# A change to a kernel

A Trainium2 kernel in Tile. Each change is traced through the code before it is run; then its result is given, and at the end why.

## The inputs

From the reference program:

~~~python
D_MODEL = 1024
BATCH = 1
SEQ = 256
DEPTH = 2
D_MIX = D_MODEL
SB_HEAD_DIM = 64
SB_HEADS = (D_MIX // 2) // SB_HEAD_DIM
SB_WIDTH = SB_HEADS * SB_HEAD_DIM
SB_BLOCK = 128
GLA_HEADS = 4
GLA_DV = (D_MIX // 2) // GLA_HEADS
GLA_DK = GLA_DV // 2
GLA_K_WIDTH = GLA_HEADS * GLA_DK
GLA_V_WIDTH = GLA_HEADS * GLA_DV
GLA_RANK = 16
GLA_GATE_NORM = 16.0
GLA_CHUNK = 64
D_IN_PROJ = 3 * SB_WIDTH + 2 * GLA_K_WIDTH + 2 * GLA_V_WIDTH + GLA_RANK
N_GROUPS = 4
EXPERTS_PER_GROUP = 8
TOP_K_IN_GROUP = 2
D_EXPERT = 256
N_MOD = 6
EPS = 1e-6
GRID_W = 64
ROPE_THETA = 10000.0
NEG_INF = -1e30
Q_BLOCK = 128
MLA_HEADS = 4
MLA_Q_RANK = 192
MLA_KV_RANK = 128
MLA_NOPE_DIM = 64
MLA_ROPE_DIM = 32
MLA_V_DIM = 64
DIFF_HEADS = 4
DIFF_QK_DIM = 32
DIFF_V_DIM = 64
SWA_Q_HEADS = 4
SWA_KV_HEADS = 2
SWA_GROUP = SWA_Q_HEADS // SWA_KV_HEADS
SWA_HEAD_DIM = 64
WINDOW = 128
SWA_BLOCK = 128
NA_HEADS = 4
NA_HEAD_DIM = 64
NA_ROWS_MAX = 8
NA_COLS = 16
D_FF = 4 * D_MODEL
def setup_inputs(seed=0):
    out = dict(first_inputs(seed))
    for name, value in second_inputs(seed + 1).items():
        if name != "x":
            out[name + "_2"] = value
    return out
def setup_inputs(seed=0):
    import zlib
    import numpy as np
    out = dict(_drawn_inputs(seed))
    spreads = {}
    factors = {'norm_mix': 2.989,
     'b_gk': 2.969,
     'q_gain': 8.0,
     'k_gain': 5.098,
     'gla_gain': 5.491,
     'b_router_grp': 24.198,
     'b_router_exp': 17.467,
     'mla_q_norm_g_2': 13.916,
     'diff_lambda_k1_2': 2.923,
     'diff_lambda_q2_2': 4.029,
     'diff_lambda_k2_2': 8.0,
     'diff_subln_g_2': 8.728,
     'swa_sinks_2': 8.0,
     'norm_ffn': 5.751,
     'mla_kv_norm_g_2': 3.412,
     'na_rpb_2': 4.207,
     'out_g_mla_2': 6.679,
     'out_g_swa_2': 5.666,
     'out_g_na_2': 6.193,
     'norm2_g_2': 3.384}
    for name, (base, spread) in spreads.items():
        noise = np.random.default_rng([zlib.crc32(name.encode()), seed]).standard_normal(out[name].shape)
        drawn = base * np.exp(spread * noise) if base else spread * noise
        out[name] = __import__('jax').numpy.asarray(drawn.astype(out[name].dtype))
    for name, factor in factors.items():
        out[name] = (out[name] * factor).astype(out[name].dtype)
    return out
~~~

## The kernel

This version passes the check below. Parts that the changes do not touch are left out, as marked.

~~~python
import itertools
import math
from contextlib import ExitStack
import numpy as np
import concourse.bass as bass
from concourse import mybir
F32 = mybir.dt.float32
F32R = mybir.dt.float32r
I32 = mybir.dt.int32
AF = mybir.ActivationFunctionType
ALU = mybir.AluOpType
AX = mybir.AxisListType
PSUM = bass.MemoryType.PSUM
P = 128
S = 256
D = 1024
KT = D // P
EPS = 1e-6
CAP = 32
NEG = -1e30
STICK = (1,) * 18
# ... lines 22 to 28 stand in the diff
    for name, n in (
        ("ident", 128), ("tri16", 128), ("strict", 128), ("ones", 128), ("iota", 32), ("desc4", 4), ("desc8", 8),
        ("lrb", 1), ("end", 0),
        ("c64", 128), ("s64", 128), ("c32", 64), ("s32", 64), ("swa", 256), ("end2", 0),
        ("ntri", 128), ("nones", 128), ("negm", 128),
        ("rows", 128),
    ):
        CST[name] = (col, n)
# ... lines 37 to 52 left out
class Kern:
# ... lines 54 to 57 left out
        self.wp = pool("wp", NSTREAM)
        self.n = 0
        self.pin = False
    def name(self, s):
        self.n += 1
        return f"{s}_{self.n}"
# ... lines 64 to 66 left out
    def ps(self, tag="tr"):
        return self.pp.tile([P, 512], F32, tag="p_" + tag, name=self.name("p_" + tag), bufs=self.nb[tag])
    def pd(self):
        return self.ps("d")
    def tl(self, pool, shape, tag, dt=F32, bufs=None):
        kw = {} if bufs is None else {"bufs": bufs}
        return pool.tile(shape, dt, tag=tag, name=self.name(tag), **kw)
    def c(self, name):
        a, n = CST[name]
        if a >= CST_1:
            return self.cst2[:, a - CST_1 : a - CST_1 + n]
        return self.cst[:, a : a + n]
# ... lines 79 to 84 left out
    def mm(self, out, lhsT, rhs, start, stop, skip=False):
        self.keep(self.nc.tensor.matmul(out, lhsT, rhs, start=start, stop=stop, skip_group_check=skip))
    def tr(self, out, in_, n=P):
        self.keep(self.nc.tensor.transpose(out, in_, self.c("ident")[:n, :n]))
# ... lines 89 to 91 left out
    def all(self, gen):
        for _ in gen:
            pass
        return self.got
    def plan(self, items):
        self.items, self.sent, self.ready, self.held = items, 0, [], {}
        self.free = [self.wp] * NSTREAM
    def more(self, pool):
        self.wx = pool
        self.free += [pool] * NMORE
    def pump(self):
        while self.sent < len(self.items) and self.free:
            key, src, shape = self.items[self.sent]
# ... lines 105 to 116 left out
    def next(self, key):
        self.pump()
        got, w, pool = self.ready.pop(0)
        assert got == key, (got, key)
        self.held[id(w)] = (w, pool)
        return w
# ... lines 123 to 125 left out
    def rstd(self, ss, n, div, pool, rows=P):
# ... lines 127 to 138 left out
    def x_sq(self, t, h, pool, bufs=None):
# ... lines 140 to 156 left out
    def products(self, o, w, act, ks, first, last, n, base=0):
        step = self.sw // 512
        for k0 in ks[::step]:
            wh, wl = self.split(w[:, k0 - base : k0 - base + step, :])
            for kk in range(step):
                k = k0 + kk
                for t in range(2):
                    ts = slice(t * P, (t + 1) * P)
                    hi, lo = (a(k, ts) if callable(a) else a[:, k, ts] for a in act)
                    self.mm(o[t][:, :n], hi, wh[:, kk, :], k == first, False)
                    self.mm(o[t][:, :n], hi, wl[:, kk, :], False, False)
                    self.mm(o[t][:, :n], lo, wh[:, kk, :], False, k == last)
    def dense_tok(self, key, act, n, tag="d"):
        o = [self.ps(tag), self.ps(tag)]
        step = self.sw // 512
        for k in range(0, KT, step):
            if k % 4 == 0:
                w = self.next(key)
# ... lines 175 to 177 left out
            if k + step < KT:
                yield
        self.got = o
        yield
    def dense_feat(self, key, act, tag="d"):
# ... lines 183 to 185 left out
        for half in range(2):
            w = self.next(key)
# ... lines 188 to 206 left out
    def hilo_ps(self, hi, lo, ps, gain=None):
# ... lines 208 to 216 left out
    def setup(self):
# ... lines 218 to 225 left out
        self.x = self.tl(self.cp, [P, 2, D], "x")
# ... lines 227 to 235 left out
        nc.vector.tensor_scalar(e, e, 1.0, None, op0=ALU.add)
# ... lines 237 to 239 left out
        nc.vector.tensor_copy(self.crep, e[:, :].unsqueeze(2).to_broadcast([P, KT, 32]))
# ... lines 241 to 245 left out
        for l in range(2):
            nc.vector.tensor_scalar(self.qg8[:, l : l + 1], self.s(l, "qg"), 0.125, None, op0=ALU.mult)
    def small(self, l, queue):
        nc, d = self.nc, self.d
        self.lw = self.tl(self.fp, [P, KT, 32], "lw")
        queue.dma_start(self.lw, d["lr"][l])
        self.gk = self.tl(self.fp, [P, S], "gk")
# ... lines 253 to 259 stand in the diff
        ps = self.ps(tag)
        rows = self.tl(pool, [P, 512], "brow3" if b == 3 else "brow", bufs=1)
        if b == 1:
            nc.scalar.dma_start(rows[0:64, :], self.d["bg1"][l])
        if b == 3:
            nc.scalar.dma_start(rows, self.d["bg3"][l])
        for j in range(nt):
            w = self.next("a")
# ... lines 268 to 274 left out
            if j == nt - 1:
                if b == 1:
                    nc.vector.tensor_tensor(rows[0:64, :], ps[0:64, :], rows[0:64, :], op=ALU.add)
                    nc.scalar.copy(rows[64:128, :], ps[64:128, :])
                else:
                    u = self.tl(pool, [P, 512], "acc") if b == 3 else rows
                    nc.scalar.copy(u, ps)
            yield
        if b == 3:
            pick = self.tl(pool, [P, P], "rows")
            c0, n = CST["rows"]
            nc.scalar.dma_start(pick, self.d["cst"][:, c0 : c0 + n])
            nc.vector.tensor_tensor(rows, u, rows, op=ALU.add)
            self.gf = self.gate(rows, [slice(0, 64), slice(64, 128)], pick, self.tl(pool, [P, D], "gf"), "d")
        else:
# ... lines 290 to 292 left out
            for j in range(4):
                o, u = pt[:, j * n : (j + 1) * n], rows[:, j * P : (j + 1) * P]
                if full:
                    self.mm(o, u, pick, True, True, True)
                else:
                    self.mm(o, u, pick[:, 0::2], True, False, True)
                    self.mm(o, u, pick[:, 1::2], False, True, True)
            c0 = (0, 16, 32, 40, 0, 8)[b]
            mod = self.mod[l][:, c0 : c0 + 4 * n].rearrange("p (g j) -> p j g", j=4)
            pt = pt[:, : 4 * n].rearrange("p (j g) -> p j g", g=n)
            if b == 1:
# ... lines 304 to 310 stand in the diff
            pg = self.ps(tag)
            self.mm(pg, pick[rs, :], rows[rs, :], True, True)
            self.nc.scalar.copy(dst[:, h * 512 : (h + 1) * 512], pg)
        return dst
    def mod_cols(self, l, shift, scale, gain, pool):
        nc = self.nc
        A = self.tl(pool, [P, KT], "modA")
        nc.vector.scalar_tensor_tensor(A, self.mod[l][:, scale * 8 : scale * 8 + 8], 1.0, gain, op0=ALU.add, op1=ALU.mult)
        return A, self.mod[l][:, shift * 8 : shift * 8 + 8]
    def xn(self, pool, xn=None):
        r = self.x_rstd(pool)
        parts = []
        for i in range(4):
            cs = slice(i * S, (i + 1) * S)
            u = xn[:, :, cs] if xn is not None else self.tl(pool, [P, 2, S], "b2x", bufs=4)
# ... lines 326 to 329 left out
    def transposed(self, src, k0, tag="tr"):
        ps = self.ps(tag)
        for i in range(2):
            for t in range(2):
                self.tr(ps[:, i * S + t * P : i * S + (t + 1) * P], src[:, t, (k0 + i) * P : (k0 + i + 1) * P])
        return ps
    def modulated(self, xn, A, B, pool, act=None, f32=None, xT=None):
        nc = self.nc
        for k2 in range(KT // 2):
            ps = xT[k2] if xT else self.transposed(xn[k2], 0)
            for i in range(2):
                k = 2 * k2 + i
                src, a, b = ps[:, i * S : (i + 1) * S], A[:, k : k + 1], B[:, k : k + 1]
                if f32 is not None and k % 2:
                    nc.vector.tensor_scalar(f32[:, k, :], src, a, b, op0=ALU.mult, op1=ALU.add)
# ... lines 345 to 360 left out
    def mixer1(self, l):
        nc, tc = self.nc, self.tc
        with ExitStack() as es:
# ... lines 364 to 367 left out
            o1 = es.enter_context(tc.tile_pool(name=f"o1{l}", bufs=1))
            self.banks(es, d=2, z=3, o=1, tr=2)
            if l == 0:
                for t in range(2):
                    for h in range(2):
                        self.x_sq(t, h, wk)
                u = self.tl(wk, [P, 2, 512], "b4", bufs=1)[:, 0, 0:384]
                nc.sync.dma_start(u, self.d["cst"][:, CST_2 : CST_2 + 384])
# ... lines 376 to 382 stand in the diff
                for _ in self.ada(0, 0, o1, "o", "d"):
                    pass
            else:
                next(ada)
                next(ada)
            A, B = self.mod_cols(l, 0, 1, self.s(l, "nm"), o1)
            act = self.acts(ap)
            self.modulated(xn, A, B, wk, act, xT=xT)
            def tok(j):
                return self.dense_tok(f"i{j}", act, 512)
            def steps(gen, n):
                for _ in range(n):
                    next(gen)
            def qk():
                qn = self.tl(wk, [P, 2, 512], "b4", bufs=1)
                ss = self.tl(wk, [P, 16], "qk_ss")
                for t in range(2):
                    nc.scalar.copy(qn[:, t, :], self.got[t])
                for t in range(2):
                    sq = self.tl(wk, [P, 512], "b2")
                    nc.scalar.activation(sq, qn[:, t, :], AF.Square)
                    nc.vector.tensor_reduce(ss[:, t * 8 : t * 8 + 8], sq.rearrange("p (h e) -> p h e", e=64),
                                            axis=AX.X, op=ALU.add)
                r = self.rstd(ss, 16, 64, wk)
                u = qn.rearrange("p t (h e) -> p (t h) e", e=64)
                nc.vector.tensor_tensor(u, u, r.unsqueeze(2).to_broadcast([P, 16, 64]), op=ALU.mult)
                return qn
            def qk_T(j, qn):
                gain = self.qg8[:, l : l + 1] if j == 0 else self.s(l, "kg")
                for i in range(2):
                    ps = self.transposed(qn, 2 * i)
                    for pr in range(2):
                        nc.scalar.activation(qkT[2 * i + pr][:, j, :], ps[:, pr * S : (pr + 1) * S], AF.Copy, scale=gain)
            with tc.tile_pool(name=f"gp{l}", bufs=1) as gp:
                o = self.all(tok(4))
                steps(ada, 2 - 2 * l)
                gv = self.tl(gp, [P, 2, 512], "gv")
# ... lines 420 to 422 left out
                gqk = self.tl(gp, [P, 4, S], "gqk")
# ... lines 424 to 426 left out
                g = self.gla(l, gqk, gv, lrT, wk, gp, o1)
                steps(ada, 2)
                next(g)
                q = tok(0)
                steps(q, 3)
                next(g)
                steps(q, 5)
                qn = qk()
                steps(ada, 2)
                next(g)
                k = tok(1)
                steps(k, 1)
                next(g)
                steps(k, 3)
                next(g)
                qkT = [self.tl(wk, [P, 2, S], "b2x", bufs=4) for _ in range(4)]
                qk_T(0, qn)
                steps(k, 2)
                steps(ada, 2)
                steps(k, 2)
# ... lines 447 to 457 stand in the diff
            ms = [None] * 4
            act_of = lambda i: lambda k, ts: (ms[k][:, i, ts] if k < 4 else mg[i][:, k, ts])
            mix = [act_of(0), act_of(1)]
            ws, y = {}, []
            def out(h, ks):
                if len(y) == h:
                    y.append([self.ps("dz"[h]), self.ps("dz"[h])])
                for k in ks:
                    w = ws.get((h, k // 4))
                    if w is None:
                        w = ws[h, k // 4] = self.next("p")
                    self.products(y[h], w, mix, [k], 0, 3, 512, k - k % 4)
                    if k in (3, 7):
                        self.done(w)
# ... lines 472 to 489 stand in the diff
            for n in STICK:
                next(head, None)
                for _ in range(n):
                    next(fill)
            for _ in head:
                pass
            for _ in fill:
                pass
            def residual(h):
                hs = slice(h * 512, (h + 1) * 512)
                for t in range(2):
                    u = self.tl(wk, [P, 512], "b2")
                    nc.vector.tensor_tensor(u, y[h][t], self.gm[:, hs], op=ALU.mult)
                    nc.vector.tensor_tensor(self.x[:, t, hs], self.x[:, t, hs], u, op=ALU.add)
# ... lines 504 to 510 left out
    def stick(self, l, qkT, v, ms, wk, kp):
        nc = self.nc
        z_, sp_, w_, o_ = {}, {}, {}, {}
        def scores(h):
            hs = slice(64 * (h % 2), 64 * (h % 2) + 64)
            z = z_[h] = self.ps("z")
            q, k = qkT[h // 2][hs, 0, :], qkT[h // 2][hs, 1, :]
# ... lines 518 to 521 left out
            a = self.tl(kp, [P, 384], "s_a", bufs=3)
# ... lines 523 to 526 left out
            nc.vector.scalar_tensor_tensor(sp, z[:, :384], 0.0, a, op0=ALU.max, op1=ALU.add)
            sh = self.tl(kp, [P, 384], "s_r", F32R, bufs=3)
            nc.vector.tensor_copy(sh, sp)
            sl = self.tl(kp, [P, 384], "s_r", F32R, bufs=3)
            nc.vector.tensor_tensor(sl, sp, sh.bitcast(F32), op=ALU.subtract)
            sp_[h] = (sh, sl)
        def sums(h):
# ... lines 534 to 539 left out
            w = w_[h] = self.tl(kp, [P, 384], "s_a", bufs=3)
            nc.scalar.activation(w, z[:, :384], AF.Exp)
        def values(h):
            hs = slice(64 * (h % 2), 64 * (h % 2) + 64)
# ... lines 544 to 547 left out
            self.mm(o[hs, 0:S], v[:, 0, h * 64 : h * 64 + 64], w[:, 0:S], True, False, True)
            self.mm(o[hs, P:S], v[:, 1, h * 64 : h * 64 + 64], w[:, S:384], False, True, True)
# ... lines 550 to 553 left out
        for i in range(10):
            if i < 8:
                scores(i)
            yield
            if 0 < i < 9:
                sums(i - 1)
            yield
            if i > 1:
                values(i - 2)
    def low_rank(self, act, wk):
        nc = self.nc
        po = self.ps()
        for i, (kk, a) in enumerate((kk, a) for kk in range(2) for a in act):
            for g in range(4):
                k = 2 * g + kk
# ... lines 569 to 572 left out
    def gla(self, l, gqk, gv, lrT, wk, gp, o1):
# ... lines 574 to 577 left out
        lg = self.logsig(y, [P, 512], wk, "ls")
        yield
# ... lines 580 to 586 left out
        bl = self.tl(o1, [P, 8], "g_bl")
# ... lines 588 to 590 left out
        nc.vector.tensor_tensor(kd.rearrange("p (n c) -> p n c", c=64), bl.unsqueeze(2).to_broadcast([P, 8, 64]), b3,
# ... lines 592 to 599 left out
        nc.vector.tensor_tensor(flat(ki), flat(ki), enb, op=ALU.mult)
        dec = self.tl(o1, [P, 8], "g_dec")
        nc.scalar.activation(dec, bl, AF.Exp)
        yield
        pk = self.ps()
        for f in range(2):
            for t in range(2):
# ... lines 607 to 613 stand in the diff
                for t in range(2):
                    ts = slice(t * P, (t + 1) * P)
                    hs = slice(64 * par, 64 * par + 64)
                    self.mm(p[:, (f * 2 + t) * P : (f * 2 + t + 1) * P], ki[hs, f, ts], qd[hs, f, ts], True, True)
            nc.vector.tensor_copy(sc[:, par, :, :], p.rearrange("p (a b) -> p a b", b=P))
        scf = sc.rearrange("p a b c -> p (a b) c")
        nc.gpsimd.affine_select(scf, scf, pattern=[[0, 8], [1, P]], compare_op=ALU.is_ge, fill=0.0, base=0,
                                channel_multiplier=-1)
        nc.gpsimd.memset(scf[0:64, :, 64:P], 0.0)
        yield
# ... lines 624 to 631 left out
        st = self.tl(gp, [P, 3, 2, P], "g_st")
        nc.vector.tensor_copy(st[:, 0, :, :], kv[0][:, 0:S].rearrange("p (f e) -> p f e", e=P))
        for n, src in ((1, kv[1][:, 0:S]), (2, kv[0][:, S:512])):
            for f in range(2):
                nc.vector.scalar_tensor_tensor(st[:, n, f, :], st[:, n - 1, f, :], dec[:, f * 4 + n : f * 4 + n + 1],
                                               src[:, f * P : (f + 1) * P], op0=ALU.mult, op1=ALU.add)
        yield
        op = [self.ps("z"), self.ps("z")]
        for par in range(2):
            for f in range(2):
                h = 2 * f + par
                hs = slice(64 * par, 64 * par + 64)
                for t in range(2):
                    cs = slice((f * 2 + t) * P, (f * 2 + t + 1) * P)
                    self.mm(op[par][:, cs], sc[:, par, f * 2 + t, :], gv[:, t, h * P : (h + 1) * P], True, False, True)
                    for half in range(2):
                        n = 2 * t + half
# ... lines 649 to 655 stand in the diff
            nc.scalar.activation(sq, op[par], AF.Square)
            nc.vector.tensor_reduce(ss[:, par * 4 : par * 4 + 4], sq.rearrange("p (a b) -> p a b", b=P), axis=AX.X, op=ALU.add)
# ... lines 658 to 672 stand in the diff
            for par in range(2):
                for t in range(2):
                    self.tr(ps[:, par * S + t * P : par * S + (t + 1) * P], on[:, par, (2 * f + t) * P : (2 * f + t + 1) * P])
            ks = slice(4 + 2 * f, 6 + 2 * f)
            self.hilo_ps(mix[0][:, ks, :].rearrange("p a b -> p (a b)"),
                         mix[1][:, ks, :].rearrange("p a b -> p (a b)"), ps, self.s(l, "gg"))
    def first_max(self, src, shape, desc, pool, tag):
        nc = self.nc
        lead = shape[1:-1]
        up = lambda u: u.unsqueeze(len(shape) - 1).to_broadcast(shape)
        d = self.c(desc).unsqueeze(1)
        d = (d if len(lead) == 1 else d.unsqueeze(1)).to_broadcast(shape)
# ... lines 685 to 693 left out
    def moe(self, l):
        nc, tc = self.nc, self.tc
        with ExitStack() as es:
            self.pin = True
            big = es.enter_context(tc.tile_pool(name=f"mb{l}", bufs=1))
            wk = es.enter_context(tc.tile_pool(name=f"mw{l}", bufs=2))
            route = ExitStack()
            self.banks(route, d=4, tr=4)
            A, B = self.mod_cols(l, 3, 4, self.s(l, "nf"), big)
            gate = self.ada(l, 3, big, "d")
            more = self.ada(1, 5, big, "d") if l == 0 else iter(())
            pb = self.ps("d")
            for k in range(KT):
                self.mm(pb[0:1, 0:36], B[:, k : k + 1], self.rw[:, k, :], k == 0, k == KT - 1, True)
            bw = self.tl(big, [1, 36], "bw")
            nc.vector.tensor_copy(bw, pb[0:1, 0:36])
            next(gate)
            next(gate)
            self.mm(pb[:, 64:100], self.c("ones")[0:1, :], bw, True, True, True)
            lb = self.tl(big, [P, 36], "lb")
            nc.vector.tensor_tensor(lb, pb[:, 64:100], self.s(l, "rb"), op=ALU.add)
# ... lines 715 to 721 stand in the diff
                    k = 2 * k2 + i
                    src, a = ps[:, i * S : (i + 1) * S], A[:, k : k + 1]
                    if i:
                        nc.vector.tensor_scalar(hT[:, k, :], src, a, None, op0=ALU.mult)
                    else:
                        nc.scalar.activation(hT[:, k, :], src, AF.Copy, scale=a)
            next(more, None)
            next(more, None)
            pl = self.ps("d")
            for t in range(2):
                for k in range(KT):
                    self.mm(pl[:, t * 64 : t * 64 + 36], hT[:, k, t * P : (t + 1) * P], self.rw[:, k, :], k == 0, k == KT - 1, True)
            r = self.x_rstd(wk)
            xn = self.tl(big, [P, 2, D], "xn")
            lg = self.tl(big, [P, 2, 36], "lg")
            for t in range(2):
                nc.vector.scalar_tensor_tensor(lg[:, t, :], pl[:, t * 64 : t * 64 + 36], r[:, t : t + 1], lb, op0=ALU.mult, op1=ALU.add)
            if l:
                next(gate)
                next(gate)
            for _ in range(2):
                next(more, None)
# ... lines 744 to 746 left out
            m1, oh1 = self.first_max(el, E, "desc8", big, "f2")
            gmx, goh = self.first_max(gl, [P, 2, 4], "desc4", big, "f1")
            s2 = self.tl(big, E, "s2")
            nc.vector.scalar_tensor_tensor(s2, oh1, -3e38, el, op0=ALU.mult, op1=ALU.add)
            m2, oh2 = self.first_max(s2, E, "desc8", big, "f3")
            msk = self.tl(big, [P, 2, 32], "msk")
            m4 = msk.rearrange("p t (g e) -> p t g e", e=8)
            nc.vector.tensor_tensor(m4, oh1, oh2, op=ALU.add)
            nc.vector.tensor_tensor(m4, m4, goh.unsqueeze(3).to_broadcast(E), op=ALU.mult)
            pr = self.ps("d")
            self.mm(pr[:, 0:32], self.c("strict"), msk[:, 0, :], True, True)
            self.mm(pr[:, 32:64], self.c("ones"), msk[:, 0, :], True, False)
            self.mm(pr[:, 32:64], self.c("strict"), msk[:, 1, :], False, True)
            for t in range(2):
                for h in range(2):
                    hs = slice(h * 512, (h + 1) * 512)
                    nc.scalar.activation(xn[:, t, hs], self.x[:, t, hs], AF.Copy, scale=r[:, t : t + 1])
# ... lines 764 to 770 stand in the diff
                                            self.c("iota").unsqueeze(1).to_broadcast([P, 8, CAP]),
                                            rk[:, t, e0 : e0 + 8].unsqueeze(2).to_broadcast([P, 8, CAP]), op=ALU.is_equal)
            places(0)
            ge = self.tl(big, [P, 2, 4], "ge")
            nc.vector.tensor_tensor(ge, gl, gmx.unsqueeze(2).to_broadcast([P, 2, 4]), op=ALU.subtract)
            nc.scalar.activation(ge, ge, AF.Exp)
            gs = self.tl(big, [P, 2], "gs")
            nc.vector.tensor_reduce(gs, ge, axis=AX.X, op=ALU.add)
            e2 = self.tl(big, [P, 2, 4], "e2")
            nc.vector.tensor_tensor(e2, m2, m1, op=ALU.subtract)
            nc.scalar.activation(e2, e2, AF.Exp)
            dn = self.tl(big, [P, 2, 4], "dn")
            nc.vector.scalar_tensor_tensor(dn, e2, 1.0, gs.unsqueeze(2).to_broadcast([P, 2, 4]), op0=ALU.add, op1=ALU.mult)
# ... lines 784 to 786 left out
            comb = self.tl(big, [P, 2, 32], "comb")
            c4 = comb.rearrange("p t (g e) -> p t g e", e=8)
            nc.vector.tensor_tensor(c4, oh1, dn.unsqueeze(3).to_broadcast(E), op=ALU.mult)
            nc.vector.tensor_tensor(s2, oh2, e2.unsqueeze(3).to_broadcast(E), op=ALU.mult)
            nc.vector.tensor_tensor(c4, c4, s2, op=ALU.add)
            self.mm(pr[:, 64:96], self.c("ones"), msk[:, 0, :], True, False)
            self.mm(pr[:, 64:96], self.c("ones"), msk[:, 1, :], False, True)
            cnt = self.tl(big, [P, 1], "cnt")
            nc.vector.tensor_reduce(cnt, pr[:, 64:96], axis=AX.X, op=ALU.max)
            cnti = self.tl(big, [1, 1], "cnti", I32)
            nc.vector.tensor_copy(cnti, cnt[0:1, :])
            over = self.tl(big, [P, 2, 32], "over")
            nc.vector.scalar_tensor_tensor(over, rk, float(CAP) - 0.5, comb, op0=ALU.is_gt, op1=ALU.mult)
            if l == 0:
                self.small(1, nc.scalar)
            for _ in more:
                pass
            route.close()
            self.banks(es, y=4, g=1, d=3)
            def gather(q):
                xg = self.tl(wk, [P, KT, P], "xg")
                qs = slice(q * P, (q + 1) * P)
                for k4 in range(2):
                    ps = self.ps("d")
                    for i in range(4):
                        ks = slice((4 * k4 + i) * P, (4 * k4 + i + 1) * P)
                        for t in range(2):
                            self.mm(ps[:, i * P : (i + 1) * P], xn[:, t, ks], pm[:, t, qs], t == 0, t == 1)
                    for i in range(4):
                        k = 4 * k4 + i
                        src = ps[:, i * P : (i + 1) * P]
                        if i % 2:
                            nc.scalar.activation(xg[:, k, :], src, AF.Identity, scale=A[:, k : k + 1], bias=B[:, k : k + 1])
                        else:
                            nc.vector.tensor_scalar(xg[:, k, :], src, A[:, k : k + 1], B[:, k : k + 1], op0=ALU.mult, op1=ALU.add)
                return xg
            def weights(q):
                pc = self.tl(wk, [P, 2, P], "pc")
                for t in range(2):
                    nc.gpsimd.tensor_tensor(pc[:, t, :].rearrange("p (e r) -> p e r", r=CAP),
                                            pm[:, t, q * P : (q + 1) * P].rearrange("p (e r) -> p e r", r=CAP),
                                            comb[:, t, 4 * q : 4 * q + 4].unsqueeze(2).to_broadcast([P, 4, CAP]), op=ALU.mult)
                ps = self.ps("d")
                for t in range(2):
                    self.tr(ps[:, t * P : (t + 1) * P], pc[:, t, :])
# ... lines 832 to 834 left out
            y = [self.ps("y") for _ in range(4)]
            xg = gather(0)
            for _ in gate:
                pass
# ... lines 839 to 841 left out
            for q in range(8):
                pg = self.ps("g")
                for k in range(KT):
                    w = self.next("e")
                    for e in range(4):
                        self.mm(pg[32 * e : 32 * e + 32, :], xg[:, k, 32 * e : 32 * e + 32], w[:, e, :], k == 0, k == KT - 1)
                    self.done(w)
                if q < 7:
                    xg = gather(q + 1)
                pct = weights(q)
                sg = self.tl(wk, [P, 256], "e_s")
                nc.scalar.activation(sg, pg[:, 0:256], AF.Silu)
                if q == 7:
                    self.exp_ln()
                hh = self.tl(wk, [P, 256], "e_h")
                nc.vector.tensor_tensor(hh, sg, pg[:, 256:512], op=ALU.mult)
                pt = self.ps("d")
                for f in range(2):
                    self.tr(pt[:, f * P : (f + 1) * P], hh[:, f * P : (f + 1) * P])
                ht = self.tl(wk, [P, 2, P], "e_t")
                nc.vector.tensor_copy(ht, pt[:, :S].rearrange("p (a b) -> p a b", b=P))
                pd = [self.ps("d"), self.ps("d")]
                for f in range(2):
                    for h in range(2):
                        w = self.next("e")
                        for e in range(4):
                            self.mm(pd[h][32 * e : 32 * e + 32, :], ht[:, f, 32 * e : 32 * e + 32], w[:, e, :], f == 0, f == 1)
                        self.done(w)
                ys = self.tl(wk, [P, D], "e_y")
                for h in range(2):
                    hs = slice(h * 512, (h + 1) * 512)
                    nc.vector.tensor_tensor(ys[:, hs], pd[h], self.gf[:, hs], op=ALU.mult)
                for h in range(2):
                    for t in range(2):
                        self.mm(y[t * 2 + h], pct[:, t * P : (t + 1) * P], ys[:, h * 512 : (h + 1) * 512], q == 0, q == 7)
                if q == 3:
# ... lines 878 to 915 stand in the diff
                    ht = self.tl(wk, [P, 2, P], "e_t")
# ... lines 917 to 931 stand in the diff
        for k2 in range(KT // 2):
            ps = self.transposed(self.x, 2 * k2, tags[k2 % len(tags)])
            for i in range(2):
                k = 2 * k2 + i
                self.hilo_ps(hi[:, k, :], lo[:, k, :], ps[:, i * S : (i + 1) * S], self.s(l, gname, k))
        return hi, lo
    def rope(self, dst, src, heads, dim, t, wk):
# ... lines 939 to 943 left out
        for a, b in ((0, half), (half, 0)):
            nc.gpsimd.tensor_tensor(u[:, :, a : a + half], src[:, :, b : b + half],
                                    sin[:, a : a + half].unsqueeze(1).to_broadcast([P, heads, half]), op=ALU.mult)
        nc.vector.tensor_tensor(dst, src, cos.unsqueeze(1).to_broadcast([P, heads, dim]), op=ALU.mult)
        nc.vector.tensor_tensor(dst, dst, u, op=ALU.add)
    def softmax(self, src, scale, nm, sm, wk, sink=None):
# ... lines 950 to 958 left out
        for t in range(2):
            ts = slice(t * S, (t + 1) * S)
            nc.scalar.activation(p[:, ts], src[:, ts], AF.Exp, scale=scale, bias=nm[:, t : t + 1], accum_out=sm[:, t : t + 1])
        return p
    def scores(self, q, k):
        ps = self.ps("sc")
# ... lines 965 to 967 left out
    def probs_T(self, p, i, wk):
        nc = self.nc
        ps = self.ps()
        for kt in range(2):
            for t in range(2):
                self.tr(ps[:, kt * S + t * P : kt * S + (t + 1) * P], p[:, t * S + kt * P : t * S + (kt + 1) * P])
# ... lines 974 to 979 left out
    def apply_v(self, pT, v, c0, ov, h):
        for t in range(2):
            for kt in range(2):
                self.mm(ov[:, t * S + h * 64 : t * S + (h + 1) * 64], pT[:, kt * S + t * P : kt * S + (t + 1) * P],
                        v[:, kt, c0 : c0 + 64], kt == 0, kt == 1, True)
    def heads(self, t):
        return t.rearrange("p t h -> p (t h)").unsqueeze(2).to_broadcast([P, 8, 64])
    def to_mix(self, m, on, gains, mix):
        ps = self.transposed(on, 0)
        for i in range(2):
            self.hilo_ps(mix[0][:, 2 * m + i, :], mix[1][:, 2 * m + i, :], ps[:, i * S : (i + 1) * S], gains[i])
    def mixer_out(self, ov, sm, wk):
# ... lines 992 to 994 left out
        on = self.tl(wk, [P, 2, S], "on")
        nc.vector.tensor_tensor(on.rearrange("p t (h e) -> p (t h) e", e=64), ov.rearrange("p (a e) -> p a e", e=64),
# ... lines 997 to 999 left out
        for t in range(2):
            nc.scalar.activation(sq[:, t * S : (t + 1) * S], on[:, t, :], AF.Square, accum_out=ss[:, t : t + 1])
        r = self.rstd(ss, 2, 256, wk)
        for t in range(2):
            nc.scalar.activation(on[:, t, :], on[:, t, :], AF.Copy, scale=r[:, t : t + 1])
        return on
    def mixer2(self, l):
        nc, tc, d = self.nc, self.tc, self.d
        with ExitStack() as es:
# ... lines 1009 to 1012 left out
            o1 = es.enter_context(tc.tile_pool(name=f"oq{l}", bufs=1))
            self.banks(es, d=2, sc=3, tr=2, ov=1)
            self.cst2 = self.tl(o1, [P, CST_2 - CST_1], "cst2")
            nc.scalar.dma_start(self.cst2, d["cst"][:, CST_1:CST_2])
            mw = self.tl(o1, [P, 2048], "mw")[:, :1280]
            nc.scalar.dma_start(mw, d["mw"][l])
            stats = lambda n: (self.tl(o1, [P, 2, 4], n + "_n"), self.tl(o1, [P, 2, 4], n + "_s"))
            act = self.raw_acts(l, "n1", ap, "a", ("tr", "ov", "d", "d"))
# ... lines 1021 to 1025 left out
            A = self.tl(o1, [P, 2, 352], "mA")
# ... lines 1027 to 1043 left out
            pa, pb = self.ps("tr"), self.ps("ov")
# ... lines 1045 to 1059 left out
                pq = self.ps("sc")
                self.mm(pq[:, :384], cT[:, 0, ts], mw[:, 0:384], True, False)
                self.mm(pq[:, :384], cT[:64, 2, ts], mw[:64, 384:768], False, True)
                pk = self.ps(("tr", "ov")[t])
# ... lines 1064 to 1082 left out
                ps = self.ps(("tr", "sc", "ov", "sc")[j])
# ... lines 1084 to 1176 left out
            def diff_out(ov):
# ... lines 1178 to 1181 left out
                on = self.tl(wk, [P, 2, S], "on")
# ... lines 1183 to 1209 left out
            ps_, pT, ov, on = {}, {}, {}, {}
# ... lines 1211 to 1225 left out
                        ov[m] = self.ps("ov")
# ... lines 1227 to 1233 left out
            y1 = [self.ps("sc"), self.ps("sc")]
# ... lines 1235 to 1239 left out
            for h, (w, y) in enumerate(((self.w0, self.y0), (w1, y1))):
                self.products(y, w, mix, range(6, 8), 0, KT - 1, 512, 4)
                self.done(w)
                for t in range(2):
                    xs = self.x[:, t, h * 512 : (h + 1) * 512]
                    nc.vector.tensor_tensor(xs, y[t], xs, op=ALU.add)
                    self.x_sq(t, h, wk, 3)
            self.pin = False
    def ffn2(self, l):
        nc, tc = self.nc, self.tc
        with ExitStack() as es:
# ... lines 1251 to 1253 left out
            self.banks(es, y=4, d=2, tr=2)
# ... lines 1255 to 1258 left out
            y = [self.ps("y") for _ in range(4)]
            todo = []
            def down(c, u):
                for half in range(2):
                    w = self.next("d")
                    uh, ul = u[half]
                    for f in range(2):
# ... lines 1266 to 1268 left out
                        for t in range(2):
                            ts = slice(f * S + t * P, f * S + (t + 1) * P)
                            for h in range(2):
                                hs = slice(h * 512, (h + 1) * 512)
                                o = y[t * 2 + h]
                                self.mm(o, uh[:, ts], wh[:, 0, hs], first, False)
                                self.mm(o, uh[:, ts], wl[:, 0, hs], False, False)
                                self.mm(o, ul[:, ts], wh[:, 0, hs], False, last)
# ... lines 1277 to 1293 left out
            for h in range(2):
                for t in range(2):
                    xs = self.x[:, t, h * 512 : (h + 1) * 512]
                    nc.vector.scalar_tensor_tensor(xs, y[t * 2 + h], r2[:, t : t + 1], xs, op0=ALU.mult, op1=ALU.add)
                    self.x_sq(t, h, wk)
    def final(self):
        nc, tc = self.nc, self.tc
        with tc.tile_pool(name="fin", bufs=2) as wk:
            g = self.tl(wk, [P, D], "fg")
            nc.scalar.dma_start(g, self.d["fg"].to_broadcast([P, D]))
            r = self.x_rstd(wk)
            o = self.out.rearrange("(t p) f -> p t f", p=P)
            for t in range(2):
                y = self.tl(wk, [P, D], "fo")
# ... lines 1308 to 1311 left out
    def stream(self, d):
        items = []
        def add(key, src, shape):
            items.append((key, src.rearrange("p (a b) -> p a b", b=shape[1]) if len(shape) == 2 else src, shape))
        def ada(l, b):
            c0 = (0, 2048, 4096, 5120, 0, 1024)[b]
            if b < 2:
                return [("a", d["w_ada"][l, k * P : (k + 1) * P, c0 : c0 + 2048], (2048,)) for k in range(KT)]
            return [("a", d["w_ada"][l, j * 2 * P : (j + 1) * 2 * P, c0 : c0 + D].rearrange("(k p) n -> p k n", p=P), (2, D))
                    for j in range(4)]
        def halves(key, src, a):
            n = src.shape[1] // 2
            for h in range(2):
                add(key, src[:, h * n : (h + 1) * n], (a, n // a))
        for l in range(2):
            if l == 0:
                items += ada(0, 0)
            more = ada(l, 1) + ada(l, 2) + (ada(1, 4) if l == 0 else [])
            for j in ("mm" if l else "") + "4" + ("" if l else "mm") + "3mm0mm1mm25":
                if j == "m":
# ... lines 1332 to 1340 stand in the diff
                    halves("e", d["wmoe"][l, q, j], 4)
        for l in range(2):
            halves("m", d["wm"][l], 4)
            for j in range(4):
                halves("s", d["w2"][l, j], 4)
            for j in range(2):
                halves("w", d["wo2"][l, j], 4)
# ... lines 1348 to 1352 left out
        return items
    def run(self):
        self.plan(self.stream(self.d))
        first = ExitStack()
        self.more(first.enter_context(self.tc.tile_pool(name="wx", bufs=NMORE)))
        self.fp = first.enter_context(self.tc.tile_pool(name="fp", bufs=1))
        self.setup()
        steps = [("mix0", lambda: self.mixer1(0)), ("moe0", lambda: self.moe(0)),
# ... lines 1361 to 1363 left out
        for name, f in steps:
# ... lines 1365 to 1372 left out
def _constants():
# ... lines 1374 to 1384 left out
    put("ones", 1.0)
    put("rows", (i % 32 == 0)[:, None])
# ... lines 1387 to 1444 left out
def layout(a):
# ... lines 1446 to 1467 left out
    wm = np.empty((2, 8, 6, P, 4096), np.float32)
# ... lines 1469 to 1513 left out
~~~

## The check

Each version is built for the chip and then run in the instruction-level simulator with its race detector on. The run must end, and the outputs must be finite and agree with the reference within bounds. A version can fail by a data race, a semaphore race, a deadlock, NaN or inf, wrong values, a read of memory that it has not written, or a refusal by the build. The simulator fills memory that was never written with NaN and refuses most reads of bytes that still belong to an earlier tile. Tile gives a tile its slot at its first write; tiles of one tag take their slots in the order in which the code first writes them, while other ready work may be reordered; a deadlock over slots is found when the kernel is built. The race detector takes semaphore waits and drains, with what follows from them, as order. Queue order serves between TensorE's matmuls and transposes, except in the row-tile case below; on another engine it does not order a compute instruction's write after an earlier compute instruction's read, whatever the distance. It also counts as data races, when nothing orders them, two engines on one PSUM bank and 32-partition quadrant, reads included; two matmuls from different row tiles of one tiling mode into one bank and quadrant; and two Pool instructions in which different Q7 cores both read or both write the same 16 partitions, the cores being counted from each operand's start partition. A wait on an engine's compute instruction covers its earlier compute instructions. Most reads of SBUF or PSUM bytes last written under another tensor's name are refused, padding included.

## Change 1, to the kernel above

~~~diff
--- before.py
+++ after.py
@@ -22,7 +22,7 @@
 FILLS = (2, 2, 2, 2, 2, 2, 2, 2, 1, 0, 0, 1, 1, 0, 0, 1, 1)
 BLOCK2 = ("m", "s", "w", "u", "d")
 NSTREAM = 6
-NMORE = 8
+NMORE = 9
 CST = {}
 def _cst_layout():
     col = 0
@@ -253,7 +253,7 @@
         queue.dma_start(self.gk, d["gk"][l])
         self.rw = self.tl(self.fp, [P, KT, 36], "rw")
         queue.dma_start(self.rw, d["rw"][l])
-    def ada(self, l, b, pool, tag="o", tag2="tr"):
+    def ada(self, l, b, pool, tag="o", tag2="tr", gate_pool=None):
         nc = self.nc
         full = b < 2
         nt = 8 if full else 4
@@ -304,7 +304,7 @@
                 mod, pt = mod[:, :, 2:4], pt[:, :, 2:4]
             nc.vector.tensor_tensor(mod, pt, mod, op=ALU.add)
         if b == 1:
-            self.gm = self.gate(rows, [slice(0, 1), slice(32, 33)], self.c("ones"), self.tl(pool, [P, D], "gate"), "tr")
+            self.gm = self.gate(rows, [slice(0, 1), slice(32, 33)], self.c("ones"), self.tl(gate_pool, [P, D], "b4", bufs=1), "tr")
         yield
     def gate(self, rows, parts, pick, dst, tag):
         for h, rs in enumerate(parts):
@@ -376,7 +376,7 @@
                 nc.vector.tensor_copy(self.cstr[:, 0:384], u)
                 nc.vector.tensor_copy(self.identr, self.c("ident"))
             xn = self.xn(wk)
-            ada = itertools.chain(self.ada(l, 1, o1), self.ada(l, 2, o1, "tr"), self.ada(1, 4, o1, "tr") if l == 0 else ())
+            ada = itertools.chain(self.ada(l, 1, o1, gate_pool=wk), self.ada(l, 2, o1, "tr"), self.ada(1, 4, o1, "tr") if l == 0 else ())
             xT = None
             if l == 0:
                 xT = [self.transposed(xn[k2], 0, ("tr", "z")[k2 % 2]) for k2 in range(KT // 2)]
@@ -447,11 +447,11 @@
                 qn = qk()
             kp = es.enter_context(tc.tile_pool(name=f"kp{l}", bufs=1))
             v_ = tok(2)
-            steps(v_, 3)
+            steps(v_, 4)
+            qk_T(1, qn)
+            steps(v_, 1)
             steps(ada, 1)
             steps(v_, 3)
-            qk_T(1, qn)
-            steps(v_, 2)
             v = self.tl(kp, [P, 2, 512], "v")
             for t in range(2):
                 nc.scalar.copy(v[:, t, :], self.got[t])
@@ -472,18 +472,30 @@
                     yield
             def gate():
                 yield from tok(5)
-                gr = self.tl(kp, [P, 2, 512], "gr")
+                for par in range(2):
+                    u = self.on[:, par, :].rearrange("p (a b) -> p a b", b=P)
+                    nc.vector.tensor_tensor(u, u, self.r_on[:, par * 4 : par * 4 + 4].unsqueeze(2).to_broadcast([P, 4, P]), op=ALU.mult)
                 for t in range(2):
                     ls = self.logsig(self.got[t], [P, 512], wk, "ls")
                     nc.scalar.activation(ls, ls, AF.Exp)
-                    nc.vector.tensor_tensor(gr[:, t, :], ls, self.got[t], op=ALU.mult)
-                self.gla_gated(l, self.on, self.r_on, gr)
-                yield from ada
-                yield from out(0, (0, 1))
+                    nc.vector.tensor_tensor(ls, ls, self.got[t], op=ALU.mult)
+                    u = self.on.rearrange("p a (f t e) -> p a f t e", t=2, e=P)[:, :, :, t, :]
+                    nc.vector.tensor_tensor(u, u, ls.rearrange("p (f a e) -> p a f e", a=2, e=P), op=ALU.mult)
+                for _ in range(4):
+                    next(ada)
+                    yield
+                yield from out(0, (0,))
+                next(ada)
                 nonlocal mg
                 mg = self.acts(ap)
                 self.gla_out(l, self.on, mg)
-                yield from out(0, (4, 5, 6, 7, 2))
+                for _ in range(4 if l == 0 else 0):
+                    next(ada)
+                    yield
+                yield from out(0, (1, 4, 5, 6, 7))
+                for _ in ada:
+                    pass
+                yield from out(0, (2,))
             mg = None
             fill = gate()
             head = self.stick(l, qkT, v, ms, wk, kp)
@@ -607,7 +619,7 @@
                 self.tr(pk[:, t * S + f * P : t * S + (f + 1) * P], kd[:, f * S + t * P : f * S + (t + 1) * P])
         kt = self.tl(gp, [P, 2, S], "g_kt")
         nc.scalar.copy(kt, pk.rearrange("p (a b) -> p a b", b=S))
-        sc = self.tl(gp, [P, 2, 4, P], "g_sc")
+        sc = self.tl(o1, [P, 2, 4, P], "g_on")
         for par in range(2):
             p = self.ps("z")
             for f in range(2):
@@ -649,7 +661,7 @@
                         if n:
                             self.mm(op[par][64 * half : 64 * half + 64, cs], qd[hs, f, n * 64 : n * 64 + 64],
                                     st[hs, n - 1, f, :], False, n in (1, 3), True)
-        on = self.tl(o1, [P, 2, 512], "g_on")
+        on = sc.rearrange("p a b c -> p a (b c)")
         ss = self.tl(o1, [P, 8], "g_ss")
         for par in range(2):
             sq = self.tl(wk, [P, 512], "b2")
@@ -658,15 +670,6 @@
             nc.scalar.copy(on[:, par, :], op[par])
         self.on, self.r_on = on, self.rstd(ss, 8, P, o1)
         yield
-    def gla_gated(self, l, on, r, gr):
-        nc = self.nc
-        for par in range(2):
-            u = on[:, par, :].rearrange("p (a b) -> p a b", b=P)
-            nc.vector.tensor_tensor(u, u, r[:, par * 4 : par * 4 + 4].unsqueeze(2).to_broadcast([P, 4, P]), op=ALU.mult)
-            for f in range(2):
-                h = 2 * f + par
-                nc.vector.tensor_tensor(u[:, 2 * f : 2 * f + 2, :], u[:, 2 * f : 2 * f + 2, :], gr[:, :, h * P : (h + 1) * P],
-                                        op=ALU.mult)
     def gla_out(self, l, on, mix):
         for f in range(2):
             ps = self.ps()
@@ -715,7 +718,7 @@
             if l == 0:
                 next(gate)
                 next(gate)
-            hT = self.tl(big, [P, KT, S], "hT")
+            hT = self.tl(big, [P, KT, S], "b8")
             for k2 in range(KT // 2):
                 ps = self.transposed(self.x, 2 * k2)
                 for i in range(2):
@@ -764,7 +767,7 @@
             rk = self.tl(big, [P, 2, 32], "rk")
             nc.vector.tensor_scalar(rk, msk, -1024.0, 1024.0, op0=ALU.mult, op1=ALU.add)
             nc.vector.tensor_tensor(rk, rk, pr[:, 0:64].rearrange("p (t e) -> p t e", e=32), op=ALU.add)
-            pm = self.tl(big, [P, 2, 32 * CAP], "pm")
+            pm = self.tl(big, [P, 2, 32 * CAP], "b8")
             def places(e0):
                 for t in range(2):
                     nc.vector.tensor_tensor(pm[:, t, e0 * CAP : (e0 + 8) * CAP].rearrange("p (e r) -> p e r", r=CAP),
@@ -878,38 +881,41 @@
                     v = nc.values_load(cnti[0:1, 0:1], min_val=0, max_val=S,
                                        skip_runtime_bounds_check_because="a count of the 256 tokens")
                     with tc.If(v > CAP):
-                        self.overflow(l, hT, xn, A, B, over, self.gf, wk, big)
+                        self.overflow(l, xn, A, B, over, self.gf, wk, big)
             for h in range(2):
                 for t in range(2):
                     xs = self.x[:, t, h * 512 : (h + 1) * 512]
                     nc.vector.tensor_tensor(xs, y[t * 2 + h], xs, op=ALU.add)
                     self.x_sq(t, h, wk)
-    def overflow(self, l, hT, xn, A, B, over, gf, wk, big):
+    def overflow(self, l, xn, A, B, over, gf, wk, big):
         nc, tc = self.nc, self.tc
-        for k2 in range(KT // 2):
-            ps = self.transposed(xn, 2 * k2, "d")
-            for i in range(2):
-                k = 2 * k2 + i
-                nc.vector.tensor_scalar(hT[:, k, :], ps[:, i * S : (i + 1) * S], A[:, k : k + 1], B[:, k : k + 1],
-                                        op0=ALU.mult, op1=ALU.add)
         wm = self.d["wmoe"]
-        with tc.For_i(0, 8, 1) as q:
-            ov = self.tl(big, [P, 2, 4], "o_ov")
-            for t in range(2):
-                nc.vector.tensor_copy(ov[:, t, :], over[:, t, bass.ds(q * 4, 4)])
-            for e in range(4):
-                for t in range(2):
+        hT = self.tl(wk, [P, KT, P], "xg")
+        for t in range(2):
+            for k4 in range(2):
+                ps = self.ps("d")
+                for i in range(4):
+                    self.tr(ps[:, i * P : (i + 1) * P], xn[:, t, (4 * k4 + i) * P : (4 * k4 + i + 1) * P])
+                for i in range(4):
+                    k = 4 * k4 + i
+                    nc.vector.tensor_scalar(hT[:, k, :], ps[:, i * P : (i + 1) * P], A[:, k : k + 1], B[:, k : k + 1],
+                                            op0=ALU.mult, op1=ALU.add)
+            with tc.For_i(0, 8, 1) as q:
+                ov = self.tl(big, [P, 4], "o_ov")
+                nc.vector.tensor_copy(ov, over[:, t, bass.ds(q * 4, 4)])
+                tile = lambda j, e: wm[l, bass.ds(q, 1), j].rearrange("a p (k e n) -> p e (a k) n", k=2, n=512)[:, e]
+                for e in range(4):
                     pg = self.ps("g")
                     for j in range(4):
-                        w = self.tl(big, [P, 2, 512], "o_w")
-                        nc.sync.dma_start(w, wm[l, bass.ds(q, 1), j].rearrange("a p (k e n) -> p e (a k) n", k=2, n=512)[:, e])
+                        w = self.tl(wk, [P, 2, 512], "e_y")
+                        nc.sync.dma_start(w, tile(j, e))
                         for kk in range(2):
                             k = 2 * j + kk
-                            self.mm(pg, hT[:, k, t * P : (t + 1) * P], w[:, kk, :], k == 0, k == KT - 1)
+                            self.mm(pg, hT[:, k, :], w[:, kk, :], k == 0, k == KT - 1)
                     sg = self.tl(wk, [P, 256], "e_s")
                     nc.scalar.activation(sg, pg[:, 0:256], AF.Silu)
                     hh = self.tl(wk, [P, 256], "e_h")
-                    nc.vector.scalar_tensor_tensor(hh, sg, ov[:, t, e : e + 1], pg[:, 256:512], op0=ALU.mult, op1=ALU.mult)
+                    nc.vector.scalar_tensor_tensor(hh, sg, ov[:, e : e + 1], pg[:, 256:512], op0=ALU.mult, op1=ALU.mult)
                     pt = self.ps("d")
                     for f in range(2):
                         self.tr(pt[:, f * P : (f + 1) * P], hh[:, f * P : (f + 1) * P])
@@ -917,15 +923,15 @@
                     nc.vector.tensor_copy(ht, pt[:, :S].rearrange("p (f b) -> p f b", b=P))
                     pd = [self.ps("d"), self.ps("d")]
                     for f in range(2):
-                        w = self.tl(big, [P, 2, 512], "o_w")
-                        nc.sync.dma_start(w, wm[l, bass.ds(q, 1), 4 + f].rearrange("a p (k e n) -> p e (a k) n", k=2, n=512)[:, e])
+                        w = self.tl(wk, [P, 2, 512], "e_y")
+                        nc.sync.dma_start(w, tile(4 + f, e))
                         for h in range(2):
                             self.mm(pd[h], ht[:, f, :], w[:, h, :], f == 0, f == 1)
+                    u = self.tl(wk, [P, D], "e_y")
                     for h in range(2):
                         hs = slice(h * 512, (h + 1) * 512)
-                        u = self.tl(wk, [P, 512], "e_u")
-                        nc.vector.tensor_tensor(u, pd[h], gf[:, hs], op=ALU.mult)
-                        nc.vector.tensor_tensor(self.x[:, t, hs], self.x[:, t, hs], u, op=ALU.add)
+                        nc.vector.tensor_tensor(u[:, hs], pd[h], gf[:, hs], op=ALU.mult)
+                    nc.vector.tensor_tensor(self.x[:, t, :], self.x[:, t, :], u, op=ALU.add)
     def raw_acts(self, l, gname, ap, tag, tags=("tr",)):
         hi = self.tl(ap, [P, KT, S], tag + "h", F32R)
         lo = self.tl(ap, [P, KT, S], tag + "l", F32R)
@@ -1332,9 +1338,11 @@
                     items.append(more.pop(0))
                 else:
                     halves(f"i{j}", d["wi"][l, int(j)], KT if j == "3" else 4)
-            items += more
+            at = len(items)
             for j in range(2):
                 halves("p", d["wo"][l, j], 4)
+            items[at + 1 : at + 1] = more[4:]
+            items[at:at] = more[:4]
             items += ada(l, 3) + (ada(1, 5) if l == 0 else [])
             for q in range(8):
                 for j in range(6):
~~~

### Trace

1. The hunks in order.
- `NMORE` 8 to 9: one more slot in weight pool `wx`.
- `ada` gains `gate_pool`; `self.gm` moves from `o1`, tag "gate", to `wk`, tag "b4", `bufs=1`, shape [P, 1024] F32.
- `mixer1` passes `gate_pool=wk` for block 1.
- `qk_T(1, qn)` moves ahead of `steps(ada, 1)`.
- `gate()`: tile `gr` and `gla_gated` go; scaling and gating are done in place on `self.on`; `ada` steps interleave with `out`; `gla_out` moves.
- `gla`: `sc` moves to `o1`, tag "g_on"; `on` becomes a view of `sc`.
- `moe`: `hT` and `pm` share tag "b8" in `big` (bufs 1).
- `overflow`: `hT` is a new "xg" tile per call, `t` moves outside `For_i`, `w` and `u` use tag "e_y".
- `stream`: the remaining "a" items are placed around the first "p" item.

2. Stream order against `self.next`, which asserts `got == key`. `ada(b)` takes nt steps plus one closing step: 9 for b=1, 5 for b=2, 5 for b=4.
l=0: `more` holds 8+4+4 = 16 items; the string "4"+"mm"+"3mm0mm1mm25" pops 8 and leaves 8. Steps before `v_`: 2+2+2+2 = 8. `steps(ada, 1)` is the closing step of block 1 and takes no item.
l=1: `more` holds 12, 8 popped, 4 left. Steps: two `next(ada)`, 0, 2, 2, 2 = 8. Same position.
New stream after "i5" for l=0: `more[4:]` goes in at `at+1`, then `more[:4]` at `at`: a a a a, p, a a a a, p, p, p. Consumption: four `next(ada)` take 4 "a"; `out(0,(0,))` takes "p" for (0,0); `next(ada)` closes block 2; four `next(ada)` take 4 "a"; k=1 reuses `ws[0,0]`; k=4 takes "p" for (0,1); `for _ in ada` closes block 4. The orders agree.
For l=1 `more[4:]` is empty: a a a a, p, p, p, p; `range(0)` skips, and `for _ in ada` finds the chain at its end. Agreement again.

3. Does `fill` run dry inside the `STICK` loop of 18 `next(fill)`? Yields for l=1: `tok(5)` 8 (as `steps(q,3)` plus `steps(q,5)` shows), 4, 1, 5, 1 = 19. For l=0: 23. Both exceed 18.

4. Are `ms[k]` present when read? `stick` yields twice per i; head step 2i+3 runs `values(i-2)`. `values(1)` runs at step 9, `values(3)` at 13, `values(5)` at 17. Fill step numbers for l=1: k=0 at 13, k=1 at 14, k=2 at 19, after the head is drained. For l=0: k=0 at 13, k=1 at 18, k=2 at 23. With a pair of heads per `ms` entry, k=1 at 14 follows step 13. The lines that set `ms` are left out. `mg` is set before k=4 in both layers.

5. Tag "b4", one slot. Order of first writes: `u` (l=0), `qn` of q, `qn` of k, `gm`. `gm` is first written by `nc.scalar.copy(dst[...], pg)` in the closing step of block 1. The last readers of the k `qn` are the transposes in `qk_T(1, qn)`. In the old order those came after `steps(ada, 1)` and the "tr" banks could have formed a cycle; the new lines put `qk_T(1, qn)` first, so `qn` is released without anything from `gate`. All three uses are 4096 bytes per partition. `residual` reads `self.gm` while `wk` is open, and no printed line takes "b4" after it.

6. Gating arithmetic. Old: `on[par, (2f+t)*P + e] *= gr[t, (2f+par)*P + e]`. New: `u` is `on` as "p a f t e" at fixed t, giving [P, a=2, f=2, e=128]; `ls` is "p (f a e) -> p a f e", column f*256 + a*128 + e = (2f+a)*128 + e. For a=1, f=0: old column 128+e, new 128+e. For a=1, f=1: 384+e in both. Operands have three free dims, start at partition 0, and lie in SBUF. `ls * self.got[t]` has one PSUM input. `ls` is consumed before the next `logsig` returns.

7. `on` over `sc`. `sc[:, par, f*2+t, :]` is read as lhsT by the matmuls into `op[par]`; `nc.scalar.copy(on[:, par, :], op[par])` overwrites that `par` half only and reads the bank those matmuls write, so it waits on them. It is one tile under one name; Tile tracks write after read. [P,2,4,128] equals [P,2,512] in bytes, and `o1` outlives `gp`.

8. PSUM in the fill: d=2, z=3, o=1, tr=2. Before, `ada` drained ahead of `out`; now block 4 holds `ps` on "tr" over four steps while `y[0]` holds both "d". `gla_out` runs before block 4 starts, rotating the two "tr" banks. Block 4's `ps` is released by `nc.scalar.copy(u, ps)` at j=3, and its `pt` comes later. The `stick` head uses "z"; its `o` tag is left out, but the block ran beside the head before too, on the same tag, and one "tr" bank stays free. The held "p" slot is one of 15, so `pump` still has room.

9. Tag "b8", one slot of 8192 bytes for both shapes. The last readers of `hT` are the `pl` matmuls; `pm` is first written in `places(0)` from `rk`, which derives from `lg` and so from `pl`. No cycle. `overflow` no longer receives the old `hT`.

10. `overflow`. It is entered at q==3, after `gather(4)`: that "xg" tile is live for q=4 and holds one of 2 slots. The tile of q=3 was released by its `pg` matmuls, so the new `hT` takes the other slot and is held across both loops; `gather(5)` follows the `If`. `hT` is fully written (k=0..7) before each `For_i`, and rewritten for t=1 after the first loop ends. "e_y": `ys` of q=3 has been read by the `y` matmuls. Four `w` rotate over 2 slots, each released by its matmuls. Two down `w` fill both slots; `u` waits for the first, released by the f=0 matmuls, which do not need `u`. "d" has 3 banks: `pt`, `pd[0]`, `pd[1]`. Matmul operands are F32 as before. Whether a tile first written inside `If` may be read inside a nested `For_i` the Trainium skill does not say; the old code read an outer tile there.

11. Space. A stream slot is 2048 F32 = 8192 bytes, added while `first` is open. `mixer1` loses "gate" 4096, `gr` 4096 after `gp`, and `g_sc` 4096 within `gp`: 8192 saved in each phase. `moe` loses one 8192 tile, `o_w` 4096 and `e_u` 2 × 2048. Net growth is zero or below; the full total cannot be formed from the printed lines.

12. Weighing. No fault follows from the printed lines. The riskiest new access is the write of `gm` into the single "b4" slot, closed by `qk_T(1, qn)` standing before `steps(ada, 1)`. Remaining doubt lies in slot handling inside the `If` and in the SBUF total. The forecast is a pass.

Verdict before the run: it passes the check (chance of passing: 72 in 100).

### Result

The version passed the check.

## Why change 1 passed

A near version deadlocked:

~~~text
DeadlockException: Deadlock detected!
Tile pc_734_3161 (needed by I-3162, InstTensorTensor from kernel.py::819) is waiting for a slot of tag 'pc' of pool 'mw0' (bufs=2); all of that tag's slots are held by pc_682_2909, pc_708_3035.
Tile xg_550_2447 (needed by I-2446, BassTileConditionalBlock from kernel.py::873) is waiting for a slot of tag 'xg' of pool 'mw0' (bufs=2); only 1 of that tag's slots is held (by xg_533_2362), but this control-flow block can't start until as many are free as its body uses.
[cut]
~~~

From that version to this one:

~~~diff
--- before.py
+++ after.py
@@ -450,6 +450,7 @@
             steps(v_, 4)
             qk_T(1, qn)
+            steps(v_, 1)
             steps(ada, 1)
-            steps(v_, 4)
+            steps(v_, 3)
             v = self.tl(kp, [P, 2, 512], "v")
             for t in range(2):
@@ -481,10 +482,19 @@
                     u = self.on.rearrange("p a (f t e) -> p a f t e", t=2, e=P)[:, :, :, t, :]
                     nc.vector.tensor_tensor(u, u, ls.rearrange("p (f a e) -> p a f e", a=2, e=P), op=ALU.mult)
-                yield from ada
-                yield from out(0, (0, 1))
+                for _ in range(4):
+                    next(ada)
+                    yield
+                yield from out(0, (0,))
+                next(ada)
                 nonlocal mg
                 mg = self.acts(ap)
                 self.gla_out(l, self.on, mg)
-                yield from out(0, (4, 5, 6, 7, 2))
+                for _ in range(4 if l == 0 else 0):
+                    next(ada)
+                    yield
+                yield from out(0, (1, 4, 5, 6, 7))
+                for _ in ada:
+                    pass
+                yield from out(0, (2,))
             mg = None
             fill = gate()
@@ -881,6 +891,6 @@
         nc, tc = self.nc, self.tc
         wm = self.d["wmoe"]
+        hT = self.tl(wk, [P, KT, P], "xg")
         for t in range(2):
-            hT = self.tl(wk, [P, KT, P], "xg")
             for k4 in range(2):
                 ps = self.ps("d")
@@ -1329,7 +1339,9 @@
                 else:
                     halves(f"i{j}", d["wi"][l, int(j)], KT if j == "3" else 4)
-            items += more
+            at = len(items)
             for j in range(2):
                 halves("p", d["wo"][l, j], 4)
+            items[at + 1 : at + 1] = more[4:]
+            items[at:at] = more[:4]
             items += ada(l, 3) + (ada(1, 5) if l == 0 else [])
             for q in range(8):
~~~

The tight place is tag "xg" of pool `mw0` (`bufs=2`) at the `tc.If(v > CAP)` block. The block is traced at `q == 3`, after `xg = gather(q + 1)`. That gathered tile holds one slot until the `pg` matmuls of q=4 read it, and those stand after the block. So 2 − 1 = 1 slot is free.

The deciding rule comes from the message: a "control-flow block can't start until as many are free as its body uses".

The near version had `hT = self.tl(wk, [P, KT, P], "xg")` inside `for t in range(2):`, which puts two "xg" tiles in the body against one free slot. Its message names this: xg_550_2447, needed by the `BassTileConditionalBlock`, waits for a slot, while "only 1 of that tag's slots is held (by xg_533_2362)", likely the tile of `gather(4)`. The wait of pc_734_3161 on tag 'pc' is likely a consequence of the stalled block; the message is cut.

This version takes `hT` once, above the loop, and rewrites it for each `t`, so the body needs one slot. The earlier kernel took no "xg" tile in `overflow`: it was handed `hT` from `big`. Tag "e_y" has no tile live across the block, since `ys` is consumed by the `y` matmuls ahead of it. Behaviour on the chip: not run.

The trace in hindsight. Step 10 decided it: one "xg" slot held by `gather(4)`, the other taken by the single `hT`. It lacked the rule that this block needs the slots that its body takes to be free at entry, and so tested "e_y" by rotation alone. Step 12 ranked the "b4" write as riskiest; the near run points to "xg" at the `If`. Steps 4, 8 and 11 rested on left-out lines: the setting of `ms`, the tag of `o` in `values`, the pool sizes. The pass settles slot handling at the `If` and the SBUF total for the build; nothing printed shows whether the run entered `overflow`.

To carry over. When a change makes the body of a `tc.If` take tiles from a tag that is also used outside it, and the body itself uses none of that tag's tiles that are live across the block, count the slots of that tag that the body uses, which are its tiles with python loops unrolled but no more than `bufs`, against `bufs` minus the tiles still live across the block. Tag "e_y" shows the cap: the body takes far more than two such tiles, and with both slots free at entry the build passed.
